# A change to a kernel

A Trainium2 kernel in raw Bass. Each change is traced through the code before it is run; then its result is given, and at the end why.

## The inputs

From the reference program:

~~~python
D_MODEL = 1024
BATCH = 1
SEQ = 256
DEPTH = 1
HEAD_DIM = 64
FOX_HEADS = 8
SWA_HEADS = 8
SWA_KV_HEADS = 2
SWA_GROUP = SWA_HEADS // SWA_KV_HEADS
WINDOW = 128
Q_BLOCK = 128
ROPE_THETA = 10000.0
N_GROUPS = 8
EXPERTS_PER_GROUP = 8
N_EXPERTS = N_GROUPS * EXPERTS_PER_GROUP
TOP_K = 2
D_EXPERT = D_MODEL // 2
MOE_BLOCK = 128
EPS = 1e-6
FOX_W = FOX_HEADS * HEAD_DIM
SWA_W = SWA_HEADS * HEAD_DIM
SWA_KV_W = SWA_KV_HEADS * HEAD_DIM
IN_SPLITS = (FOX_W, FOX_W, FOX_W, FOX_HEADS, SWA_W, SWA_KV_W, SWA_KV_W, D_MODEL, D_MODEL)
N_IN = sum(IN_SPLITS)
SPLIT_POINTS = tuple(int(v) for v in np.cumsum(IN_SPLITS)[:-1])
DEPTH_2 = 2
N_MIXERS = 2
N_MIX_HEADS = 12
W_MIX = N_MIX_HEADS * HEAD_DIM
N_MEM_HEADS = 4
W_MEM = N_MEM_HEADS * HEAD_DIM
N_MEM = 256
GMLP_CHUNK = 128
MOBA_BLOCK = 256
MOBA_TOPK = 3
MOBA_Q_BLOCK = 64
D_FF = int(math.ceil(8 * D_MODEL / 3 / 256) * 256)
ALPHA = (2.0 * DEPTH_2) ** 0.25
BETA = (8.0 * DEPTH_2) ** -0.25
LN_EPS = 1e-5
def setup_inputs(seed=0):
    out = dict(first_inputs(seed))
    for name, value in second_inputs(seed + 1).items():
        if name != "x":
            out[name + "_2"] = value
    return out
def setup_inputs(seed=0):
    import zlib
    import numpy as np
    out = dict(_drawn_inputs(seed))
    spreads = {}
    factors = {'b_gate': 4.441,
     'attn_sinks': 3.377,
     'b_group': 3.717,
     'b_expert': 4.104,
     'a_ln_v_g_2': 94.012,
     'a_ln_v_b_2': 94.418,
     'a_b_s_2': 9.187,
     'mem_2': 2.851,
     'w_mem_kv_2': 2.765}
    for name, (base, spread) in spreads.items():
        noise = np.random.default_rng([zlib.crc32(name.encode()), seed]).standard_normal(out[name].shape)
        drawn = base * np.exp(spread * noise) if base else spread * noise
        out[name] = __import__('jax').numpy.asarray(drawn.astype(out[name].dtype))
    for name, factor in factors.items():
        out[name] = (out[name] * factor).astype(out[name].dtype)
    return out
~~~

## The kernel

This version passes the check below. Parts that the changes do not touch are left out, as marked.

~~~python
import math
import numpy as np
import concourse.bass as bass
from concourse import mybir
F32 = mybir.dt.float32
F32R = mybir.dt.float32r
I32 = mybir.dt.int32
U32 = mybir.dt.uint32
ALU = mybir.AluOpType
ACT = mybir.ActivationFunctionType
X = mybir.AxisListType.X
P = 128
D = 1024
S = 256
KT = D // P
NR = 6
# ... lines 17 to 19 left out
ARENA = 49096
# ... lines 21 to 23 left out
SLOT = 4096
# ... lines 25 to 28 left out
SCALE = 0.125
# ... lines 30 to 36 left out
class Signal:
# ... lines 38 to 41 left out
    def up(self, *points, by=1):
        self.n += by
        for point in points:
            self.at[point] = self.n
        return self.sem, by
    def of(self, point):
        return self.sem, self.at[point] if Signal.counted else self.at.get(point, 0)
    def now(self):
        return self.sem, self.n
    counted = False
class Blank:
    def then_inc(self, *a):
        return self
# ... lines 55 to 61 left out
    def wait_ge(self, sem, value):
        if value > self.seen.get(sem.name, 0):
            self.seen[sem.name] = value
            if self.eng is not None:
                self.eng.wait_ge(sem, value)
    def dma_start(self, *a, **k):
        return BLANK if self.eng is None else self.eng.dma_start(*a, **k)
# ... lines 69 to 79 left out
        self.copy, self.activation = (blank, blank) if eng is None else (eng.copy, eng.activation)
# ... lines 81 to 131 left out
class Psum:
# ... lines 133 to 136 left out
    def take(self, key, signal, point, hold=False):
        i = self.free.pop(0)
        was = self.emptied[i]
        self.emptied[i] = (signal, point)
        if not hold:
            self.free.append(i)
        self.where[key] = i
        return Bank(self.tensors[i], was[0].of(was[1]) if was else (signal.sem, 0))
    def let(self, key):
        self.free.append(self.where[key])
    def copy(self):
        other = Psum(self.tensors)
        other.where = dict(self.where)
        return other
    def of(self, key):
        return self.tensors[self.where[key]]
def by_cols(t, n=S):
    return t[:, 0:KT * n].rearrange("p (c n) -> p c n", c=KT)
# ... lines 155 to 158 left out
def cols(w, at, n=S):
    return (lambda t: by_cols(t, n)), w[:, at:at + n].rearrange("(c p) n -> p c n", p=P), KT * n
# ... lines 161 to 164 left out
class Weights:
    def __init__(self, m, chunks, begin, loaded, s_hi, s_lo, s_used, split=0):
        self.raw_, self.hi_, self.lo_ = m.raw, m.hi, m.lo
        self.chunks, self.begin, self.loaded = chunks, begin, loaded
        self.s_hi, self.s_lo, self.s_used = s_hi, s_lo, s_used
        self.n_hi = self.n_lo = self.split = split
        self.at = 0
    def slot(self, i):
        return (i + self.begin) % NR
    def load(self, sp, i):
        if i >= NR and i - NR >= self.split:
# ... lines 176 to 181 stand in the diff
            act.wait_ge(*self.loaded[self.slot(i)].of(i))
            if i >= NB:
                act.wait_ge(*self.s_used.of(i - NB))
            act.copy(self.hi_[i % NB][:, 0:k], self.raw_[self.slot(i)][:, 0:k]).then_inc(*self.s_hi.up(i))
            self.n_hi = i + 1
    def lower(self, dve, n):
        for i in range(self.n_lo, min(n, len(self.chunks))):
            k = self.chunks[i][2]
            dve.wait_ge(*self.s_hi.of(i))
            dve.tensor_tensor(self.lo_[i % NB][:, 0:k], self.raw_[self.slot(i)][:, 0:k],
                              self.hi_[i % NB][:, 0:k].bitcast(F32), ALU.subtract).then_inc(*self.s_lo.up(i))
            self.n_lo = i + 1
# ... lines 194 to 201 stand in the diff
    def __init__(self, m, chunks, loaded, s_hi, s_lo, s_used):
        self.raw, self.lo, self.hi = m.raw_b, m.lo_b, m.hi_b
        self.chunks, self.loaded = chunks, loaded
        self.s_hi, self.s_lo, self.s_used = s_hi, s_lo, s_used
        self.n_hi = self.n_lo = self.at = 0
    def load(self, sp, i):
        if i >= NRAW:
            sp.wait_ge(*self.s_used.of(i - NRAW))
        view, src, _ = self.chunks[i]
        sp.dma_start(view(self.raw[i % NRAW]), src).then_inc(*self.loaded[i % NRAW].up(i, by=16))
    def upper(self, act, n):
        for i in range(self.n_hi, min(n, len(self.chunks))):
            act.wait_ge(*self.loaded[i % NRAW].of(i))
            if i >= NH:
                act.wait_ge(*self.s_used.of(i - NH))
            act.copy(self.hi[i % NH], self.raw[i % NRAW]).then_inc(*self.s_hi.up(i))
            self.n_hi = i + 1
    def lower_first(self, dve, half, signal):
        k = slice(half * (KT * S // 2), (half + 1) * (KT * S // 2))
        dve.wait_ge(*self.s_hi.of(0))
        dve.tensor_tensor(self.lo[0][:, k], self.raw[0][:, k], self.hi[0][:, k].bitcast(F32),
                          ALU.subtract).then_inc(*signal.up(0))
        self.n_lo = 1
    def lower(self, dve, n):
        for i in range(self.n_lo, min(n, len(self.chunks))):
            dve.wait_ge(*self.s_hi.of(i))
            dve.tensor_tensor(self.lo[i % NRAW], self.raw[i % NRAW], self.hi[i % NH].bitcast(F32),
                              ALU.subtract).then_inc(*self.s_lo.up(i))
            self.n_lo = i + 1
    def get(self, pe, lower=None):
        i = self.at
        self.at += 1
        pe.wait_ge(*(lower or self.s_lo).of(i))
        view = self.chunks[i][0]
        return view(self.hi[i % NH]), view(self.lo[i % NRAW]), i
class Job:
    def __init__(self, m, name, heads, qt, nkt, rows_of, score, value, mask, ready, put, sinks=None):
        self.name, self.heads, self.qt, self.nkt, self.width = name, heads, qt, nkt, P * nkt
        self.score, self.value, self.mask, self.ready, self.put, self.sinks = score, value, mask, ready, put, sinks
        self.nm, self.sm, self.rc = (m.tiny(f"{w}_{name}", heads) for w in ("nm", "sm", "rc"))
# ... lines 242 to 246 left out
    def __init__(self, first, dst, after=()):
        self.first, self.dst, self.after = first, dst, after
# ... lines 249 to 256 left out
def memory_map(nc):
# ... lines 258 to 262 left out
    m.vec, m.x = sb("vec", P), sb("x", 2 * D)
# ... lines 264 to 272 left out
    m.lo = [region(f"lo{i}", CHUNK, None, F32R) for i in range(NB)]
    m.free = m.top
    late = ARENA - 648
# ... lines 276 to 283 left out
    m.hT = [region(f"hT{i}", KT * S, m.free if i == 0 else None, F32R) for i in range(2)]
# ... lines 285 to 293 left out
    m.gates = region("gates", 16 * S, after_pj)
# ... lines 295 to 303 left out
    m.xn = region("xn", 2 * D, at)
# ... lines 305 to 324 left out
    half = KT * S
# ... lines 326 to 366 left out
class Attention:
# ... lines 368 to 387 left out
    def turn_step(self, u):
        first = max(u + 3 + 2, self.hold)
        return min(first, len(self.units) + 4)
def pe_attend(pe, ps, a, ident, fill):
    for step in [*a.steps(), len(a.units) + 4]:
        if step % 2 == 0 and step < len(a.units):
            two = a.units[step:step + 2]
            bs = [ps.take(("score", a.base + step + i), *((a.s_exps if job.mask is None else a.s_masked), a.base + step + i))
# ... lines 396 to 449 left out
def act_attend(act, ps, a, fill):
    for step in [*a.steps(), len(a.units) + 4]:
        if step % 2 == 0 and step < len(a.units):
            for u in range(step, min(step + 2, len(a.units))):
# ... lines 454 to 456 left out
                src = p3
                if job.mask is None:
                    src = ps.of(("score", a.base + u))[:, 0:nh * w].rearrange("p (h k) -> p h k", h=nh)
# ... lines 460 to 462 left out
                for i, h in enumerate(hs):
                    last = act.activation(p3[:, i, :], src[:, i, :], ACT.Exp, bias=job.nm[:, h:h + 1],
                                          scale=SCALE if job.mask is None else 1.0, accum_out=job.sm[:, h:h + 1])
# ... lines 466 to 471 left out
        for job, k in a.ripe(step):
            h0, nh = job.groups[k]
            n = a.out_at[job.name, k]
            h3, _ = pair(job.put.dst)
# ... lines 476 to 478 left out
def dve_attend(dve, ps, a, fill):
    for step in [*a.steps(), len(a.units) + 4]:
        if step % 2 == 0 and step < len(a.units):
            for u in range(step, min(step + 2, len(a.units))):
# ... lines 483 to 493 left out
                else:
                    if u >= 4:
                        dve.wait_ge(*a.s_p_turned.of(a.base + u - 4))
                    dve.scalar_tensor_tensor(p3, s3, SCALE, job.mask.unsqueeze(1).broadcast_to([P, nh, w]), ALU.mult,
                                             ALU.add).then_inc(*a.s_masked.up(a.base + u))
# ... lines 499 to 501 left out
                    else:
# ... lines 503 to 506 left out
                        if a.last(u):
                            dve.wait_ge(*a.s_peak.now())
                            dve.tensor_tensor(job.rc, job.sinks[:, 0:job.heads], job.nm, ALU.add).then_inc(
# ... lines 510 to 520 left out
        for job, k in a.ripe(step):
# ... lines 522 to 528 left out
            dve.tensor_tensor(l3[at], ps.of(("o turned", n))[:, 0:nh * 64].rearrange("p (c s) -> p c s", s=P),
                              h3[at].bitcast(F32), ALU.subtract).then_inc(*a.s_o_lo.up(n, (job.name, k)))
        if 0 <= step - 3 < len(a.units) and a.last(step - 3):
            u = step - 3
            job, _ = a.units[u]
            rc = job.rc
            dve.wait_ge(*a.s_exps.of(a.base + u))
            if job.sinks is not None:
                dve.tensor_tensor(job.sm, job.sm, rc, ALU.add).then_inc(*a.s_masked.up(("sum", a.base + u)))
# ... lines 538 to 549 left out
class Program:
# ... lines 551 to 557 left out
        self.sp = Lane(nc.sync if live else None)
        self.lanes = (self.pe, self.act, self.dve, self.pool, self.sp)
        self.ps = Psum(m.banks)
        self.first_plan()
        self.round_plan()
        self.last_plan()
    def first_plan(self):
        m, s, T = self.m, self.s, self.T
        w_in = T["w_in"][0]
        chunks = [cols(w_in, S * i) for i in range(6)] + [cols(w_in, 1536, 264), cols(w_in, 1800), cols(w_in, 2056)]
        chunks += [cols(w_in, 2312 + S * i) for i in range(8)]
        chunks += [short(T[n][0], c) for n in ("w_proj_fox", "w_proj_swa") for c in (0, 512)]
        chunks += [rows(T["w_out"][0], c) for c in (0, 2, 4, 6)]
        self.w_a = Weights(m, chunks, -len(chunks) % NR, s.ring_a, s["hi"], s["lo"], s["used"])
        self.g8, self.bfb, self.sinkb, self.inv, self.d8 = (
            m.tiny(n, k) for n, k in (("g8", 8), ("bfb", 8), ("sinkb", 8), ("inv", 32), ("d8", 8)))
        self.warm_in, self.warm_out, self.posf = m.tiny("warm_in"), m.tiny("warm_out"), m.tiny("posf", 2)
        self.pj3, self.vf3 = (w.rearrange("p (t n) -> p t n", t=2) for w in (m.pj, m.vf))
        qT3, kT3, qs3 = (w.rearrange("p (c s) -> p c s", s=S) for w in (m.qT, m.kT, m.qsT))
        def fox_score(h, qt, width):
            r = rows64(h % 2)
            return [(qT3[r, h // 2, qt * P:(qt + 1) * P], kT3[r, h // 2, 0:width]),
                    (m.cq[r, qt * P:(qt + 1) * P], m.ckv[r, h, 0:width])]
# ... lines 581 to 588 left out
                     m.m_swa[:, P:] if qt == 0 else m.m_swa[:, :], lambda: [(s["rot_out"], "k")], Put(4, m.oT),
                     sinks=self.sinkb) for qt in range(2)]
        self.mix = Attention(s, "", (m.pb_a, m.ptb_a, m.osb_a), jobs, 0, 0, hold=7)
        self.mix.s_sink = s["sink"]
        self.attended = self.mix.end - 1
    def sp_first(self):
# ... lines 595 to 601 stand in the diff
                     (T["ln_ffn_b_2"], 16), (T["final_norm"], 8)):
            flat = {1: lambda: w, 2: lambda: w.rearrange("a d -> (a d)"),
                    3: lambda: w.rearrange("a b d -> (a b d)")}[len(w.shape)]()
            sp.dma_start(m.vrow[n:n + k, :], flat.rearrange("(a p) -> a p", p=P)).then_inc(*s["vrow"].up("all", by=16))
            n += k
        sp.dma_start(m.pos_i[:, :], T["positions"][0].rearrange("(t p) -> p t", p=P),
                     allow_slow_non_contiguous=True).then_inc(*s["pos"].up("in", by=16))
        sp.dma_start(self.bfb, T["b_forget"][0].partition_broadcast(P)).then_inc(*s["biases"].up("all", by=16))
        sp.dma_start(self.sinkb, T["attn_sinks"][0].partition_broadcast(P)).then_inc(*s["biases"].up("all", by=16))
        for dst, src in ((m.wr3[:, :, 0:8], T["w_group"][0].rearrange("(p c) n -> p c n", c=KT)),
# ... lines 612 to 615 left out
            sp.dma_start(dst, src).then_inc(*s["router"].up("all", by=16))
        for i in range(NR, len(self.w_a.chunks)):
            self.w_a.load(sp, i)
        self.load_m(sp, 0)
        def free(i):
            lo, hi = m.big_at[i], m.big_at[i] + SLOT
            n = len(self.w_a.chunks)
            for k in range(NR + 2 * NB):
                if k * CHUNK < hi and (k + 1) * CHUNK > lo:
                    if k < NR:
                        sp.wait_ge(*s["lo"].of(max(c for c in range(n) if self.w_a.slot(c) == k)))
                    else:
                        sp.wait_ge(*s["used"].of(max(c for c in range(n) if c % NB == (k - NR) % NB)))
# ... lines 629 to 635 left out
        for t in range(2):
            sp.dma_start(m.kvmem[:, t * D:(t + 1) * D], T["mem_2"][0, t * P:(t + 1) * P, :]).then_inc(
                *s["mem"].up("all", by=16))
# ... lines 639 to 643 left out
    def pool_first(self):
# ... lines 645 to 683 left out
        pool.wait_ge(*s["xn_turned"].of(KT - 2))
# ... lines 685 to 693 left out
                               compare_op=ALU.not_equal, fill=1.0, base=0, pattern=[[-1, 8]],
                               channel_multiplier=1).then_inc(*own.up("ck"))
    def across(self, w, src, name, evicted, ready):
        pe = self.pe
        wh, wl, i = w.get(pe)
        sh, sl = pair(src)
# ... lines 700 to 705 stand in the diff
                last = pe.mm3(b.t[:, j * S:(j + 1) * S], wh[:, c, n], wl[:, c, n], sh[:, c, :], sl[:, c, :],
                              c + j == 0, c + j == KT)
        last.then_inc(*w.s_used.up(i, name))
    def down(self, w, src, name, evicted, ready):
        pe = self.pe
        wh, wl, i = w.get(pe)
        sh, sl = pair(src)
        b = self.ps.take(name, evicted, name)
        pe.wait_ge(*b.was)
        for c in range(KT):
            pe.wait_ge(*ready[0].of((ready[1], c // 2)))
            for t in range(2):
                at = slice(t * P, (t + 1) * P)
# ... lines 719 to 721 left out
    def onto(self, w, banks, src, name, emptied, ready, c0, begin, end, tag=None, between=None):
        pe = self.pe
        wh, wl, i = w.get(pe)
        sh, sl = pair(src)
        sides = [(t, h) for t in range(2) for h in range(2)]
        order = [(c, t, h) for t, h in sides for c in range(2)] if end else [(c, t, h) for c in range(2) for t, h in sides]
        for c, t, h in order:
            if len(banks) < 4:
                banks.append(self.ps.take((name, len(banks)), emptied, (name, len(banks)), hold=True))
# ... lines 731 to 733 left out
            n, half = slice(t * P, (t + 1) * P), slice(h * 512, (h + 1) * 512)
            last = pe.mm3(banks[2 * t + h].t[:, :], sh[:, c0 + c, n], sl[:, c0 + c, n], wh[:, c, half], wl[:, c, half],
# ... lines 736 to 740 left out
                    between()
            elif (c, t, h) == order[-1]:
                last.then_inc(*w.s_used.up(i, (name, "chunk", tag)))
    def pe_first(self):
        pe, ps, m, s, w = self.pe, self.ps, self.m, self.s, self.w_a
        b = ps.take("an", s["vec"], "attn")
# ... lines 747 to 753 stand in the diff
                b3 = bs[c // 2].t[:, :].rearrange("p (c s) -> p c s", c=2)
                for i in range(2):
                    last = pe.transpose(b3[:, i, t * P:(t + 1) * P], m.xn3[:, t, (c + i) * P:(c + i + 1) * P],
                                        m.ident[:, :])
                if t == 1:
                    last.then_inc(*s["xn_turned"].up(c))
        hT = (s["hT"], "lo")
        for n in ("q0", "q1"):
            self.across(w, m.hT, n, s["evicted"], hT)
        b = ps.take("vec", s["vec"], "all")
# ... lines 764 to 766 left out
        for n in ("k0", "k1"):
            self.across(w, m.hT, n, s["evicted"], hT)
        for n in ("v0", "v1"):
            self.down(w, m.hT, n, s["evicted"], hT)
        wh, wl, i = w.get(pe)
        sh, sl = pair(m.hT)
        for t in range(2):
            b = ps.take(("pf", t), s["evicted"], ("pf", t))
            pe.wait_ge(*b.was)
            for c in range(KT):
                at = slice(t * P, (t + 1) * P)
                last = pe.mm3(b.t[:, 0:264], sh[:, c, at], sl[:, c, at], wh[:, c, :], wl[:, c, :], c == 0, c == KT - 1)
            last.then_inc(*(s["used"].up(("pf", 0)) if t == 0 else s["used"].up(i, ("pf", 1))))
        for n in ("p0", "p1"):
            self.down(w, m.hT, n, s["evicted"], hT)
        def gate(i):
            return lambda: self.across(w, m.hT, ("gate", i), s["evicted"], hT)
        gate(0)()
        b = ps.take("forget", s["forget"], "all")
# ... lines 786 to 858 left out
        bs = [ps.take(("mem", c), s["memT"], c) for c in range(0, KT, 2)]
        for t in range(2):
            pe.wait_ge(*s["mem"].of("all"))
            for c in range(0, KT, 2):
                pe.wait_ge(*bs[c // 2].was)
# ... lines 864 to 887 left out
    def pe_gather(self, q, k0, s_gathered, s_xe):
        pe, ps, m = self.pe, self.ps, self.m
        xr4 = m.xr.rearrange("p (t k n) -> p t k n", t=2, k=8)
        s3 = m.sel[q % 2].rearrange("p (t n) -> p t n", t=2)
        b = ps.take(("xe", q, k0), s_xe, (q, k0))
# ... lines 893 to 898 left out
    def pe_turn_g(self, q):
        pe, ps, m, s = self.pe, self.ps, self.m, self.s
        g3 = m.gsel[q % 2].rearrange("p (t n) -> p t n", t=2)
        b = ps.take(("gselT", q), s["m_gselT"], q)
# ... lines 903 to 910 left out
    def act_first(self):
        act, ps, m, s, w = self.act, self.ps, self.m, self.s, self.w_a
        junk = m.gates[:, 0:D]
        act.dma_start(m.vrow_a[0:8, :], self.T["attn_norm"][0].rearrange("(a p) -> a p", p=P)).then_inc(
            *s["vrow_a"].up("in", by=16))
        self.act_warm(ACT.Sqrt)
        for t in range(2):
            ss, r1 = m.tiny(f"ss_a{t}"), m.tiny(f"r1_a{t}")
            act.wait_ge(*s[f"x{t}"].of("in"))
# ... lines 920 to 930 stand in the diff
        at = [0]
        def split(n=NB):
            w.upper(act, at[0] + n)
            at[0] += 1
        for i in range(2):
            split()
# ... lines 937 to 952 left out
        act.activation(az, az, ACT.Exp, scale=-1.0).then_inc(*s["rope_act"].up("exp"))
# ... lines 954 to 958 left out
        def gate(i):
            def go():
                split()
                act.wait_ge(*s["vec"].of("all"))
                act.wait_ge(*s["used"].of(("gate", i)))
                for h in range(2):
                    n = 2 * i + h
                    last = act.activation(m.gates[:, n * S:(n + 1) * S], ps.of(("gate", i))[:, h * S:(h + 1) * S],
                                          ACT.Identity, bias=m.vec[:, n:n + 1])
# ... lines 968 to 972 left out
        for r in (0, 64):
            act.activation(m.cq[r:r + 8, :], ps.of("forget")[r:r + 8, 0:S], ACT.Copy, scale=8.0).then_inc(
# ... lines 975 to 977 left out
        def rotated():
# ... lines 979 to 983 left out
            act.copy(m.ksT, ps.of(("rot", "k"))[:, 0:S]).then_inc(*s["rot_out"].up("k"))
        def sigmoids():
            act.wait_ge(*s["evicted"].now())
            for i in range(2):
                at_ = slice(i * 8 * S, (i + 1) * 8 * S)
                act.activation(m.gates[:, at_], m.gates[:, at_], ACT.Sigmoid).then_inc(*s["sigmoid"].up(i))
# ... lines 990 to 992 left out
        for i in range(2):
            split()
            for j in (0, 2):
                at_ = slice((4 * i + j) * S, (4 * i + j + 2) * S)
                act.wait_ge(*s["gated"].of(("sum", i, j)))
                act.copy(m.mT[0][:, at_], m.gates[:, 8 * S:][:, at_]).then_inc(*s["mT_hi"].up((i, j), "all"))
# ... lines 999 to 1001 left out
        for t in range(2):
# ... lines 1003 to 1005 left out
            self.copy_x(act.copy, t, t)
# ... lines 1007 to 1010 left out
        for t in range(2):
            act.wait_ge(*s["rms_dve"].of(("scale", "h", t)))
            act.activation(xr4[:, t].rearrange("p k n -> p n k"), m.x3[:, t, :].rearrange("p (n k) -> p n k", k=8),
                           ACT.Identity, scale=m.tiny(f"r2_h{t}")).then_inc(*s["xr"].up(t))
        self.act_warm(ACT.Exp)
        memT3 = m.memT.rearrange("p (c s) -> p c s", c=KT)
        for c in range(0, KT, 2):
            act.wait_ge(*s["mem_turned"].of(c))
            act.copy(memT3[:, c:c + 2, :], ps.of(("mem", c))[:, :].rearrange("p (c s) -> p c s", c=2)).then_inc(
                *s["memT"].up(c))
        act.wait_ge(*s["route"].of("sh"))
        act.activation(self.route["eg"], self.route["sh"], ACT.Exp).then_inc(*s["route_act"].up("eg"))
        act.wait_ge(*s["route"].of("dif"))
        act.activation(self.route["e2"], self.route["dif"], ACT.Exp).then_inc(*s["route_act"].up("e2"))
    def copy_x(self, copy, t, h):
        done = self.copied(t, h)
# ... lines 1027 to 1056 stand in the diff
        dve.tensor_copy(m.vec[:, 88:96], ps.of("an")[:, 0:8]).then_inc(*s["vec"].up("attn"))
# ... lines 1058 to 1071 stand in the diff
            at[0] += 1
        split()
        split()
        dve.wait_ge(*s["vec_turned"].of("all"))
        dve.tensor_copy(m.vec[:, 0:88], ps.of("vec")[:, 0:88]).then_inc(*s["vec"].up("all"))
        for i in range(7):
# ... lines 1078 to 1081 left out
        dve.tensor_tensor(z.rearrange("p (t h) -> p t h", t=2), self.pj3[:, :, 0:8],
                          self.bfb.unsqueeze(1).broadcast_to([P, 2, 8]), ALU.add).then_inc(*s["lf"].up("z"))
# ... lines 1084 to 1086 left out
        dve.tensor_scalar(az, az, 1.0, None, ALU.add).then_inc(*s["lf"].up("plus"))
        dve.wait_ge(*s["rope_act"].of("ln"))
        dve.scalar_tensor_tensor(lf, z, 0.0, az, ALU.min, ALU.subtract).then_inc(*s["lf"].up("lf"))
# ... lines 1090 to 1100 left out
        dve.tensor_scalar(rn, ang, 1.0 / (2 * math.pi), rnd_, ALU.mult, ALU.add).then_inc(*rope.up("turns"))
        dve.wait_ge(*rope.now())
        dve.tensor_scalar(rn, rn, -rnd_, None, ALU.add).then_inc(*rope.up("whole"))
        c1v, c2v = 6.28125, 0.001934051513671875
        for cv in (c1v, c2v, 2 * math.pi - c1v - c2v):
            dve.wait_ge(*rope.now())
            dve.scalar_tensor_tensor(ang, rn, -cv, ang, ALU.mult, ALU.add).then_inc(*rope.up(("rest", cv)))
# ... lines 1108 to 1111 left out
        dve.tensor_scalar(ang, ang, math.pi / 2, None, ALU.add).then_inc(*rope.up("quarter"))
# ... lines 1113 to 1115 left out
        dve.tensor_tensor(ang, ang, rn, ALU.add).then_inc(*rope.up("under"))
# ... lines 1117 to 1127 left out
        tmp = [w_[:, 0:320].rearrange("p (h d) -> p h d", h=10) for w_ in (m.osb_a[0], *m.pb_a[0:3])]
        dve.wait_ge(*s["rope_act"].of("sin"))
        dve.wait_ge(*s["evicted"].of("p1"))
        for t in range(2):
# ... lines 1132 to 1139 left out
            dve.tensor_tensor(tmp[3], hv[:, :, 0:32], si, ALU.mult).then_inc(*rope.up(("products", t)))
# ... lines 1141 to 1150 left out
        def fox_part(i):
            split()
            dve.wait_ge(*s["sigmoid"].of(1))
            for j in (0, 2):
                at_ = slice((4 * i + j) * S, (4 * i + j + 2) * S)
                dve.wait_ge(*s["used"].of(("on", 0, i, j)))
                dve.tensor_tensor(m.gates[:, at_], m.gates[:, at_], ps.of(("on", 0, i, j))[:, :], ALU.mult).then_inc(
# ... lines 1158 to 1164 left out
        for i in range(2):
            split()
            for j in (0, 2):
# ... lines 1168 to 1171 left out
                dve.tensor_tensor(gs, gs, ps.of(("on", 1, i, j))[:, :], ALU.mult).then_inc(
                    *s["gated"].up(("read", 1, i, j)))
                dve.wait_ge(*s["gated"].now())
                dve.tensor_tensor(gs, gs, m.gates[:, at_], ALU.add).then_inc(*s["gated"].up(("sum", i, j)))
                h, l = (z_[:, at_] for z_ in m.mT)
                dve.wait_ge(*s["mT_hi"].of((i, j)))
                dve.tensor_tensor(l, gs, h.bitcast(F32), ALU.subtract).then_inc(*s["mT"].up(2 * i + j // 2, "all"))
# ... lines 1179 to 1183 left out
        def add(t, h):
            xs = m.x3[:, t, h * 512:(h + 1) * 512]
            dve.wait_ge(*s["used"].of(("x1", 2 * t + h)))
            dve.tensor_tensor(xs, ps.of(("x1", 2 * t + h))[:, :], xs, ALU.add).then_inc(
                *s["x_attended"].up(("x1", 2 * t + h)))
        lg3 = m.lg.rearrange("p (t n) -> p t n", t=2)
        def biased(t):
            dve.wait_ge(*s["logits"].of(t))
            dve.scalar_tensor_tensor(lg3[:, t, :], ps.of(("logits", t))[:, 0:72], r[t], m.brt, ALU.mult,
                                     ALU.add).then_inc(*s["route"].up(("lg", t)))
# ... lines 1194 to 1206 left out
    def dve_mean(self, tag, t):
        dve, m, s = self.dve, self.m, self.s
        dve.wait_ge(*s["rms_act"].of(("sum", tag, t)))
        dve.tensor_scalar(m.tiny(f"r1_{tag}{t}"), m.tiny(f"ss_{tag}{t}"), 1.0 / D, EPS, ALU.mult, ALU.add).then_inc(
            *s["rms_dve"].up(("mean", tag, t)))
    def dve_scale(self, tag, t):
# ... lines 1213 to 1215 left out
        dve.reciprocal(r2, m.tiny(f"r1_{tag}{t}")).then_inc(*s["rms_dve"].up(("scale", tag, t)))
# ... lines 1217 to 1240 left out
    def round_plan(self):
# ... lines 1242 to 1246 left out
        chunks = []
# ... lines 1248 to 1268 left out
    def load_m(self, sp, i):
        view, src = self.chunks_m[i]
        ring, k = self.s.ring_m, self.slot_m(i)
        if k < NS:
            sp.dma_start(view(self.m.big[k]), src).then_inc(*ring[k].up(i, by=16))
        else:
            for j in range(2):
                n = slice(j * SLOT // 2, (j + 1) * SLOT // 2)
                sp.dma_start(self.own[j], src[:, n]).then_inc(*ring[k].up(i, by=16))
# ... lines 1278 to 1285 left out
        for _ in range(4):
# ... lines 1287 to 1293 left out
    def dve_route(self):
        dve, ps, m, s, v = self.dve, self.ps, self.m, self.s, self.route
# ... lines 1296 to 1320 left out
        dve.tensor_reduce(v["es"], v["tmp"].rearrange("p (a g) -> p a g", g=8), X, ALU.add).then_inc(*route.up("es"))
# ... lines 1322 to 1332 left out
        dve.scalar_tensor_tensor(v["eid3"], v["gif"].unsqueeze(2).broadcast_to([P, 2, 2]), 8.0, v["tif3"], ALU.mult,
                                 ALU.add).then_inc(*route.up("eid"))
# ... lines 1335 to 1340 left out
        dve.tensor_tensor(v["A3"], pick4[:, :, 0, :], pick4[:, :, 1, :], ALU.add).then_inc(*route.up("A"))
        dve.tensor_tensor(v["sh"], lg3[:, :, 0:8], v["top3"][:, :, 0:1].broadcast_to([P, 2, 8]), ALU.subtract).then_inc(
            *route.up("sh"))
        dve.tensor_tensor(v["dif"], v["top3e"][:, :, 1], v["top3e"][:, :, 0], ALU.subtract).then_inc(*route.up("dif"))
        dve.wait_ge(*route.of("A"))
        dve.wait_ge(*s["count"].of("places"))
        dve.scalar_tensor_tensor(v["pos"], ps.of("count")[:, 0:128], -float(FAR), v["Am"], ALU.add, ALU.mult).then_inc(
# ... lines 1348 to 1358 left out
        dve.tensor_reduce(rfl, cap8, X, ALU.add).then_inc(*done.up("sum"))
# ... lines 1360 to 1362 left out
        dve.tensor_reduce(v["se"], v["eg"], X, ALU.add).then_inc(*route.up("se"))
        own()
        dve.wait_ge(*s["route_act"].of("e2"))
        dve.scalar_tensor_tensor(v["gt3"][:, :, 0], v["e2"], 1.0, v["se"], ALU.add, ALU.mult).then_inc(*route.up("sum"))
# ... lines 1367 to 1369 left out
        dve.tensor_tensor(v["gt3"][:, :, 1], v["gt3"][:, :, 0], v["e2"], ALU.mult).then_inc(*route.up("gates"))
# ... lines 1371 to 1374 left out
        dve.tensor_tensor(v["G3"], ga4[:, :, 0, :], ga4[:, :, 1, :], ALU.add).then_inc(*route.up("G"))
# ... lines 1376 to 1397 left out
        dve, ps, m = self.dve, self.ps, self.m
# ... lines 1399 to 1408 left out
        sp, s, m = self.sp, self.s, self.m
# ... lines 1410 to 1412 left out
    def pe_round(self):
        pe, ps, m, s = self.pe, self.ps, self.m, self.s
# ... lines 1415 to 1445 left out
        def first(hb, xe):
# ... lines 1447 to 1460 left out
        for q in range(NQ):
# ... lines 1462 to 1467 left out
            for hb in (h1, h3):
# ... lines 1469 to 1478 left out
                last.then_inc(*used.up(*chunk, ("up", q, hb is h3)))
# ... lines 1480 to 1528 left out
    def act_round(self):
        act, ps, m, s = self.act, self.ps, self.m, self.s
        act.wait_ge(*s["rounds"].of("all"))
        for q in range(NQ):
# ... lines 1533 to 1537 left out
            for i in ([0] if q == 0 else []) + ([q + 1] if q + 1 < NQ else []):
# ... lines 1539 to 1541 left out
                act.copy(m.gselT[i % 2], ps.of(("gselT", i))[:, 0:S]).then_inc(*s["m_gselT"].up(i))
# ... lines 1543 to 1545 left out
            act.copy(m.gT, ps.of(("hT", q))[:, :]).then_inc(*s["m_hT"].up(q))
            if q in (1, 2):
                km, vm = (z[:, (q - 1) * 512:q * 512] for z in (m.kmem, m.vmem))
                act.wait_ge(*s["m_used"].of(("km", q - 1)))
                act.copy(km, ps.of(("km", q - 1))[:, :]).then_inc(*s["m_kv_out"].up(("k", q - 1)))
                act.wait_ge(*s["m_used"].of(("mem", q - 1)))
                act.copy(vm, ps.of(("vm", q - 1))[:, :]).then_inc(*s["m_kv_out"].up(("v", q - 1)))
            if q + 1 < NQ:
                self.act_y(q, s["m_y"])
    def act_y(self, q, s_y):
        act, ps, m, s = self.act, self.ps, self.m, self.s
        for h in range(2):
# ... lines 1558 to 1560 left out
            act.copy(m.ys[q % 2][:, h * 512:(h + 1) * 512], ps.of(("y", q, h))[:, :]).then_inc(*s_y.up((q, h), q))
    def dve_round(self):
        dve, ps, m, s = self.dve, self.ps, self.m, self.s
        dve.wait_ge(*s["rounds"].of("all"))
        def combine(q):
            for t in range(2):
                for h in range(2):
# ... lines 1568 to 1571 left out
                    dve.tensor_tensor(xs, ps.of(("combine", q, t, h))[:, :], xs, ALU.add).then_inc(
# ... lines 1573 to 1600 left out
    def between_rounds(self):
        nc, pe, act, dve, ps, m, s, v = self.nc, self.pe, self.act, self.dve, self.ps, self.m, self.s, self.route
# ... lines 1603 to 1611 left out
        for i, (t, h) in enumerate(((0, 0), (0, 1), (1, 0), (1, 1))):
# ... lines 1613 to 1615 left out
            dve.tensor_tensor(xs, ps.tensors[others[i]][:, :], xs, ALU.add).then_inc(*s["r_x"].up((t, h)))
# ... lines 1617 to 1626 left out
        self.ps = Psum(m.banks)
        dve.tensor_scalar(v["pos"], v["pos"], -float(CAP), None, ALU.add).then_inc(*s["r_pos"].up("next"))
# ... lines 1629 to 1636 left out
    def last_plan(self):
# ... lines 1638 to 1640 left out
        chunks = []
# ... lines 1642 to 1677 left out
    def sp_last(self):
        sp, m, s, T, w = self.sp, self.m, self.s, self.T, self.w_b
        for i in range(NRAW):
# ... lines 1681 to 1683 left out
            if i == 0:
                sp.wait_ge(*s["m_used"].of(NS))
                sp.dma_start(m.g_fin, T["final_norm"].partition_broadcast(P)).then_inc(*s["g_fin"].up("in", by=16))
        sp.wait_ge(*s["m_used"].of(("up", NQ - 1, True)))
        for dst, src in ((m.lvg, T["a_ln_v_g_2"][0]), (m.lvb, T["a_ln_v_b_2"][0])):
            sp.dma_start(dst, src.partition_broadcast(P)).then_inc(*s["lv"].up("all", by=16))
# ... lines 1690 to 1698 left out
        for i in range(NRAW, len(w.chunks)):
            w.load(sp, i)
            if i in gains:
                n, gain, bias = gains[i]
# ... lines 1703 to 1706 left out
                sp.dma_start(m.gb[0], gain.partition_broadcast(P)).then_inc(*s["gain"].up(n, by=16))
                sp.dma_start(m.gb[1], bias.partition_broadcast(P)).then_inc(*s["bias"].up(n, by=16))
        for j, (t, h) in enumerate(((0, 0), (0, 1), (1, 0), (1, 1))):
            n = slice(h * 512, (h + 1) * 512)
            sp.wait_ge(*s["x_b"].of((4, t, h)))
            sp.dma_start(T["out"][0, t * P:(t + 1) * P, n], m.x3[:, t, n]).then_inc(*s[f"out{j}"].up("out", by=16))
        for j in range(4):
            sp.wait_ge(*s[f"out{j}"].of("out"))
    def pe_last(self):
        pe, ps, m, s, w = self.pe, self.ps, self.m, self.s, self.w_b
# ... lines 1717 to 1726 left out
        def rows_tile(b, wh, wl, n, t, midway=None):
# ... lines 1728 to 1735 left out
        def lead(n, three):
            got = []
            for k, (name, evicted) in enumerate(three):
# ... lines 1739 to 1741 left out
                rows_tile(b.t, wh, wl, n, 0, (lambda: turn(n, 1)) if k == 2 else
                          (lambda: pe.wait_ge(*w.s_lo.of(0))) if n + k == 0 else None)
# ... lines 1744 to 1763 left out
        def onto_tile(wl_, banks, src, name, c0, t, begin, end, ready):
# ... lines 1765 to 1768 left out
            for c, h in order:
# ... lines 1770 to 1776 left out
                half = slice(h * 512, (h + 1) * 512)
# ... lines 1778 to 1784 left out
        def onto(banks, src, name, c0, begin, ready):
            wh, wl, i = w.get(pe)
            onto_tile((wh, wl), banks, src, name, c0, 0, begin, False, ready)
            onto_tile((wh, wl), banks, src, name, c0, 1, begin, False, ready).then_inc(*s["used_b"].up(i))
        def tail(n, banks, name, parts):
            got = []
            def first():
                src, c0, ready = parts[len(got)]
# ... lines 1793 to 1798 left out
            def rest():
                while len(got) < len(parts):
                    first()
                for k, (src, c0, ready) in enumerate(parts):
                    wl_, i = got[k]
                    end = k == len(parts) - 1
                    onto_tile(wl_, banks, src, name, c0, 1, False, end, ready).then_inc(
                        *s["used_b"].up(i, *([(name, 3)] if end else [])))
                    if k == 1 and n < 4:
                        turn(n, 0)
# ... lines 1809 to 1818 left out
        def ffn(layer):
# ... lines 1820 to 1825 left out
            for i in range(2, self.n_f):
# ... lines 1827 to 1830 left out
                if i < self.n_f - 1:
                    src, _, ready = part(i - 2)
# ... lines 1833 to 1876 left out
        first, rest = tail(3, banks1, ("mix", 1), [(cat, c0, outs) for c0 in (0, 2, 4)])
# ... lines 1878 to 1881 left out
    def act_last(self):
        act, ps, m, s, w = self.act, self.ps, self.m, self.s, self.w_b
        at = [0]
        def split(n=NH):
# ... lines 1886 to 1893 left out
        def evict(name, dst, tiles=False):
            src = ps.of(name)[:, :]
            act.wait_ge(*s["used_b"].of(name))
            act.copy(dst, src.rearrange("p (t n) -> p t n", t=2) if tiles else src).then_inc(*s["evicted_b"].up(name))
# ... lines 1898 to 1902 left out
        def upper_f(layer, i):
            if i < 2:
                act.wait_ge(*s["f_turned"].of((layer, i)))
                act.copy(m.fT[i][0], ps.of(("ft", layer, i))[:, :]).then_inc(*s["f_hi"].up((layer, i)))
                return
            act.wait_ge(*s["f"].of(("u", layer, i)))
            act.copy(m.fT[i % 3][0], m.sg[i % 2]).then_inc(*s["f_hi"].up((layer, i)))
# ... lines 1910 to 1949 left out
        def root_x(t):
            r1 = m.tiny(f"r1_z{t}")
            act.wait_ge(*s["rms_last"].of(("sum", t)))
            act.activation(r1, r1, ACT.Sqrt, scale=1.0 / D).then_inc(*s["root"].up((0, t)))
# ... lines 1954 to 1984 left out
        for i in range(0, 12, 4):
            at_ = slice((i // 2) * S, (i // 2 + 2) * S)
            act.wait_ge(*s["mixed"].of(("product", i)))
            act.copy(m.catT[0][:, at_], m.vg[:, at_]).then_inc(*s["mix_hi"].up(i))
# ... lines 1989 to 1993 left out
        def heads(name, i):
            dst = {"q": m.qb, "k": m.kb}
# ... lines 1996 to 2009 left out
    def dve_last(self):
        dve, ps, m, s, w = self.dve, self.ps, self.m, self.s, self.w_b
        at = [0]
        def split(n=NH):
            w.lower(dve, at[0] + n)
            at[0] += 1
        def lower_x(n, t, halves=(0, 1)):
            for h in halves:
# ... lines 2018 to 2020 left out
                dve.tensor_tensor(xl[:, blocks[0], blocks[1]],
                                  ps.of(("z", n, t, h))[:, :].rearrange("p (c s) -> p c s", c=4),
                                  xh[:, blocks[0], blocks[1]].bitcast(F32), ALU.subtract).then_inc(
                                      *s["xT"].up((n, t, h)))
        def normed(n, t, name):
            stat = s["stat"]
            st, ag, r1, r2 = (m.tiny(f"{k}_{n}{t}", c) for k, c in (("st", 12), ("ag", 2), ("r1", 1), ("r2", 1)))
            for h in range(2):
# ... lines 2029 to 2031 left out
                dve.scalar_tensor_tensor(zs, xs, ALPHA, ps.of((name, 2 * t + h))[:, :], ALU.mult, ALU.add).then_inc(
# ... lines 2033 to 2056 left out
        def lower_f(layer, i):
            src = ps.of(("ft", layer, i))[:, :] if i < 2 else m.sg[i % 2]
# ... lines 2059 to 2140 left out
        for _ in range(3):
# ... lines 2142 to 2170 left out
        for _ in range(4):
# ... lines 2172 to 2249 left out
~~~

## The check

Each version is built for the chip and then run in the instruction-level simulator with its race detector on. The run must end, and the outputs must be finite and agree with the reference within bounds. A version can fail by a data race, a semaphore race, a deadlock, NaN or inf, wrong values, a read of memory that it has not written, or a refusal by the build. The simulator fills memory that was never written with NaN and refuses most reads of bytes that still belong to an earlier tile.

## Change 1, to the kernel above

~~~diff
--- before.py
+++ after.py
@@ -176,6 +176,25 @@
             sp.wait_ge(*self.s_lo.of(i - NR))
         view, src, _ = self.chunks[i]
         sp.dma_start(view(self.raw_[self.slot(i)]), src).then_inc(*self.loaded[self.slot(i)].up(i, by=16))
+    def load_first(self, sp):
+        _, src, _ = self.chunks[0]
+        for h in range(2):
+            dst = by_cols(self.raw_[self.slot(0)])
+            k = slice(h * KT // 2, (h + 1) * KT // 2)
+            sp.dma_start(dst[:, k], src[:, k]).then_inc(*self.loaded[self.slot(0)].up((0, h), by=16))
+    def half(self, h):
+        return slice(h * KT * S // 2, (h + 1) * KT * S // 2)
+    def upper_first(self, act, h):
+        act.wait_ge(*self.loaded[self.slot(0)].of((0, h)))
+        k = self.half(h)
+        act.copy(self.hi_[0][:, k], self.raw_[self.slot(0)][:, k]).then_inc(*self.s_hi.up((0, h)))
+        self.n_hi = 1
+    def lower_first(self, dve, h):
+        dve.wait_ge(*self.s_hi.of((0, h)))
+        k = self.half(h)
+        dve.tensor_tensor(self.lo_[0][:, k], self.raw_[self.slot(0)][:, k], self.hi_[0][:, k].bitcast(F32),
+                          ALU.subtract).then_inc(*self.s_lo.up((0, h), *([0] if h else [])))
+        self.n_lo = 1
     def upper(self, act, n):
         for i in range(self.n_hi, min(n, len(self.chunks))):
             k = self.chunks[i][2]
@@ -194,8 +213,7 @@
     def get(self, pe, view=None):
         i = self.at
         self.at += 1
-        if i >= self.split:
-            pe.wait_ge(*self.s_lo.of(i))
+        pe.wait_ge(*self.s_lo.of(i or (0, 0)))
         view = view or self.chunks[i][0]
         return view(self.hi_[i % NB]), view(self.lo_[i % NB]), i
 class Stream:
@@ -595,7 +613,8 @@
         sp, m, s, T = self.sp, self.m, self.s, self.T
         for t in range(2):
             sp.dma_start(m.x3[:, t, :], T["x"][0, t * P:(t + 1) * P, :]).then_inc(*s[f"x{t}"].up("in", by=16))
-        for i in range(NR):
+        self.w_a.load_first(sp)
+        for i in range(1, NR):
             self.w_a.load(sp, i)
         n = 0
         for w, k in ((T["b_gate"], 16), (T["ln_mix_g_2"], 16), (T["ln_mix_b_2"], 16), (T["ln_ffn_g_2"], 16),
@@ -700,6 +719,8 @@
         b = self.ps.take(name, evicted, name)
         pe.wait_ge(*b.was)
         for c in range(KT):
+            if c == KT // 2:
+                pe.wait_ge(*w.s_lo.of(i))
             pe.wait_ge(*ready[0].of((ready[1], c // 2)))
             for j in range(2):
                 n = slice(j * P, (j + 1) * P)
@@ -747,7 +768,7 @@
         pe.wait_ge(*s["pool_a"].of("ident"))
         pe.wait_ge(*s["vrow_a"].of("in"))
         pe.transpose(b.t[:, 0:8], m.vrow_a[0:8, :], m.ident[0:8, 0:8]).then_inc(*s["vec_turned"].up("attn"))
-        bs = [ps.take(("xn", c), s["hT"], ("w", c // 2)) for c in range(0, KT, 2)]
+        bs = [ps.take(("xn", c), s["hT"], ("lo", c // 2)) for c in range(0, KT, 2)]
         for t in range(2):
             pe.wait_ge(*s["xn"].of(t))
             for c in range(0, KT, 2):
@@ -920,11 +941,16 @@
             act.activation(junk, m.x3[:, t, :], ACT.Square, accum_out=ss).then_inc(*s["rms_act"].up(("sum", "a", t)))
             act.wait_ge(*s["rms_dve"].of(("mean", "a", t)))
             act.activation(r1, r1, ACT.Sqrt).then_inc(*s["rms_act"].up(("root", "a", t)))
-        w.upper(act, 1)
+        w.upper_first(act, 0)
+        act.wait_ge(*s["vec"].of("attn"))
         for c in range(0, KT, 2):
-            n = c // 2 % 2
-            act.wait_ge(*s["hT"].of(("w", c // 2)))
-            act.copy(m.hT[0][:, c * S:(c + 2) * S], m.gates[:, n * 2 * S:(n + 1) * 2 * S]).then_inc(*s["hT_hi"].up(c // 2))
+            if c == 2:
+                w.upper_first(act, 1)
+            act.wait_ge(*s["xn_turned"].of(c))
+            for k in range(c, c + 2):
+                last = act.activation(m.hT[0][:, k * S:(k + 1) * S], ps.of(("xn", c))[:, (k - c) * S:(k - c + 1) * S],
+                                      ACT.Identity, scale=m.vec[:, 88 + k:89 + k])
+            last.then_inc(*s["hT_hi"].up(c // 2))
         def evict(name, dst, src):
             act.wait_ge(*s["used"].of(name))
             act.copy(dst, src).then_inc(*s["evicted"].up(name))
@@ -1027,30 +1053,6 @@
         (self.act if t == h else self.dve).wait_ge(*self.s["h2_turned"].of((t, h)))
         copy(self.m.h2T4[:, t, 4 * h:4 * h + 4, :],
              self.ps.of(("h2", t, h))[:, :].rearrange("p (c s) -> p c s", c=4)).then_inc(*done.up((t, h)))
-    def dve_split(self, dst, gain, off, tmp, turned, s_hi, s_w, name, midway=None):
-        dve, m = self.dve, self.m
-        late = None
-        def rest():
-            g, l, w, h = late
-            dve.wait_ge(*s_hi.of(g if name is None else (name, g)))
-            dve.tensor_tensor(l, w, h.bitcast(F32), ALU.subtract).then_inc(
-                *s_w.up(("lo", g) if name is None else (name, g)))
-        for c in range(0, KT, 2):
-            g = c // 2
-            w = tmp[:, g % 2 * 2 * S:(g % 2 + 1) * 2 * S]
-            src = turned(c)
-            for i in range(2):
-                of = 0.0 if off is None else m.vec[:, off + c + i:off + c + i + 1]
-                last = dve.tensor_scalar(w[:, i * S:(i + 1) * S], src[:, i * S:(i + 1) * S],
-                                         m.vec[:, gain + c + i:gain + c + i + 1], of, ALU.mult, ALU.add)
-            last.then_inc(*s_w.up(("w", g) if name is None else (name, "w", g)))
-            if late:
-                rest()
-            h, l = (z[:, c * S:(c + 2) * S] for z in dst)
-            late = (g, l, w, h)
-            if midway and c == 2:
-                midway()
-        rest()
     def dve_first(self):
         dve, ps, m, s, w = self.dve, self.ps, self.m, self.s, self.w_a
         dve.wait_ge(*s["vec_turned"].of("attn"))
@@ -1058,14 +1060,17 @@
         for t in range(2):
             r2 = self.dve_rms("a", t)
             dve.tensor_scalar(m.xn3[:, t, :], m.x3[:, t, :], r2, None, ALU.mult).then_inc(*s["xn"].up(t))
-        def turned(c):
-            dve.wait_ge(*s["xn_turned"].of(c))
-            if c == 0:
-                dve.wait_ge(*s["vec"].now())
-            if c >= 4:
-                dve.wait_ge(*s["hT"].of(("lo", c // 2 - 2)))
-            return ps.of(("xn", c))
-        self.dve_split(m.hT, 88, None, m.gates, turned, s["hT_hi"], s["hT"], None, lambda: w.lower(dve, 1))
+        w.lower_first(dve, 0)
+        dve.wait_ge(*s["vec"].now())
+        for c in range(0, KT, 2):
+            if c == 2:
+                w.lower_first(dve, 1)
+            dve.wait_ge(*s["hT_hi"].of(c // 2))
+            for k in range(c, c + 2):
+                h, l = (z[:, k * S:(k + 1) * S] for z in m.hT)
+                last = dve.scalar_tensor_tensor(l, ps.of(("xn", c))[:, (k - c) * S:(k - c + 1) * S],
+                                                m.vec[:, 88 + k:89 + k], h.bitcast(F32), ALU.mult, ALU.subtract)
+            last.then_inc(*s["hT"].up(("lo", c // 2)))
         at = [0]
         def split(n=NB):
             w.lower(dve, at[0] + n)
~~~

### Trace

1. The diff, hunk by hunk.
 - `Weights` gains `load_first`, `half`, `upper_first` and `lower_first`. These touch chunk 0 in `raw_[slot(0)]`, `hi_[0]`, `lo_[0]`, `loaded[slot(0)]`, `s_hi` and `s_lo`.
 - `get` waits for `s_lo` at `(0, 0)` when i is 0, and at i otherwise.
 - `sp_first` issues chunk 0 as two DMAs, then chunks 1 to 5.
 - `across` adds a wait on `s_lo.of(i)` at c = 4.
 - `pe_first` names `("lo", c // 2)` as the point that empties the four "xn" banks.
 - `act_first` uses `upper_first` and writes `hT[0]` from PSUM with a gain from `vec`.
 - `dve_split` goes.
 - `dve_first` uses `lower_first` and writes `hT[1]` with `scalar_tensor_tensor`.

2. Slot arithmetic for `load_first`. The chunks are 6 + 1 + 2 + 8 + 4 + 4 = 25, so `begin` is -25 % 6 = 5 and `slot(0)` is 5. The chunk is 8 by 256 = 2048 columns. Half 0 is c 0 to 3, columns 0 to 1023; half 1 is columns 1024 to 2047. `half(h)` gives the same ranges as `dst[:, k]`, so the converted columns match the loaded ones. Chunk 6 is the next in slot 5.

3. Semaphore values of `loaded[slot(0)]`. In `load_first`, `.then_inc(*self.loaded[self.slot(0)].up((0, h), by=16))` runs twice on one Signal: point (0, 0) is 16 and (0, 1) is 32. Both DMAs are issued back to back by `sp`, with no wait between them, so both are in flight on one semaphore. Then `upper_first(act, 0)` does `act.wait_ge(*self.loaded[self.slot(0)].of((0, h)))`, a wait for 16.

4. Question: can 16 be reached before half 0 has landed? The Trainium skill's DMA page says that a DMA's 16 increments come from engines that finish independently, that two DMAs on one issuing engine are not completed in FIFO order, and that with two DMAs in flight on one semaphore a wait for the first's count can pass on the second's early completions. Example: 10 increments from half 0 and 6 from half 1 make 16 while six engines still write half 0. The ACT copy would then read columns of `raw_` that have not arrived. Nothing else orders it: the preceding ACT waits concern `pool_a`, `x0`, `x1` and `rms_dve`, which use other Signals. The wait for 32 by `upper_first(act, 1)` is sound, since it needs all increments.

5. How other repeated increments are waited for. `s["biases"].up("all", by=16)`, `s["router"]` and `s["vrow"]` reuse one point, so `of("all")` is the final total. `load_m` puts two halves under the same point `i`, again the total. Inputs needed separately have their own Signals: `s[f"x{t}"]`. Only the new (0, 0) is an intermediate total with a second DMA in flight. The suspicion of step 4 stands: different increments can meet this wait.

6. Reuse of the slot by chunk 6. `load(sp, 6)` waits for `s_lo.of(0)`; `lower_first` registers 0 only with h = 1, value 2. By then both halves were read by ACT (through `s_hi`) and DVE. Chunk 6's wait is 48, with no earlier DMA in flight on slot 5. This one closes.

7. `s_hi` and `s_lo`. Point (0, 0) is 1 and (0, 1) is 2; chunk 1 gives 3. ACT alone raises `s_hi`, DVE alone raises `s_lo`, and those queues are strict FIFO by the skill's PSUM page. `n_hi` and `n_lo` are 1, so `upper` and `lower` begin with chunk 1. PE's `get` at i = 0 waits for 1; at c = 4 `across` waits for `s_lo.of(0)` = 2 before reading columns from 1024 on. For later chunks that wait repeats one already seen and the Lane drops it.

8. The "xn" banks. For c = 0, 2, 4, 6 ACT waits `xn_turned.of(c)`, reads the bank's two halves with scale columns 88 + c and 89 + c, and raises `hT_hi`. DVE waits for that group's `hT_hi` and then reads the same bank; so ACT and DVE do not read one bank at once. ACT's next group lies in the next bank. PE reuse waits for `("lo", c // 2)`, after the DVE read, which itself follows the ACT read.

9. Operands. ACT waits `vec.of("attn")` before using the gain, which DVE wrote as its first instruction. `scalar_tensor_tensor` has one PSUM tensor, one SBUF tensor and a `[P, 1]` scalar, and computes x·g − h with a distinct output `hT[1]`. Both outputs are SBUF. This is legal and gives the low part.

10. Removed waits. The old `("w", g)` points and the `gates` staging protected `m.gates` columns; the new path stages nothing there. Whether an omitted line still calls `dve_split` is not visible, and no printed line does.

11. Deadlock walk. DVE: vec, rms, `xn`, `lower_first(0)`, which needs only ACT's first half; ACT gets there after rms. ACT's group 0 needs the transposes, which need `xn`. At c = 2 ACT does the second half before group 1, and DVE waits for it after group 0, which ACT has already issued. No cycle appears.

12. Weighing. Values, banks, slot reuse and progress close. What remains is step 4: the wait for 16 on `loaded[5]`, with 32 increments on the way from two unordered DMAs. The ambiguity is in the program whatever the timing, and a possible stale read of `raw_` is only its consequence. The forecast is that the detector reports a semaphore race at `upper_first`'s wait for half 0.

Verdict before the run: it fails with a semaphore race (chance of passing: 9 in 100).

### Result

The version failed with a semaphore race.

~~~text
SemaphoreRace: Activation (I-1882) waits for semaphore $105 s_a_ring5 >= 16, which can be met by SP (I-1660) (incremented it to 16) and also by SP (I-1661) (incremented it to 32): on hardware the wait may pass after either.
~~~

## Trying a fix

Step 4 found this fault: Activation's wait for s_a_ring5 >= 16 is the one for half 0, I-1660 and I-1661 are the two halves' DMAs. The halves need different semaphores; moving half 1 to chunk 1's, waited for at its total, keeps both in flight.

~~~diff
--- before.py
+++ after.py
@@ -182,9 +182,9 @@
             dst = by_cols(self.raw_[self.slot(0)])
             k = slice(h * KT // 2, (h + 1) * KT // 2)
-            sp.dma_start(dst[:, k], src[:, k]).then_inc(*self.loaded[self.slot(0)].up((0, h), by=16))
+            sp.dma_start(dst[:, k], src[:, k]).then_inc(*self.loaded[self.slot(h)].up((0, h), by=16))
     def half(self, h):
         return slice(h * KT * S // 2, (h + 1) * KT * S // 2)
     def upper_first(self, act, h):
-        act.wait_ge(*self.loaded[self.slot(0)].of((0, h)))
+        act.wait_ge(*self.loaded[self.slot(h)].of(h or (0, 0)))
         k = self.half(h)
         act.copy(self.hi_[0][:, k], self.raw_[self.slot(0)][:, k]).then_inc(*self.s_hi.up((0, h)))
~~~

Ring 5 gets 16 from half 0; chunk 6 raises it to 32 only after `s_lo.of(0)`. Ring 0 gets half 1 and chunk 1, and ACT waits for their total, 32; chunk 7 adds to it only after `s_lo.of(1)`. No semaphore is new and no DMA waits on ACT, so no cycle arises. The risk left is a fault in omitted lines, such as another user of `m.gates` that relied on the removed waits. Chance of passing: 85 in 100.

The patched version passed the check.

The run confirms that the race is gone and that no other fault shows; it was not run on a chip. The patch cures the fault but adds more order than needed: ACT's half 1 conversion, and so its second `hT[0]` group, also waits for chunk 1. The forecast's "no DMA waits on ACT" is false in general: from chunk 6 on, loads wait for `s_lo`, which follows ACT's copy. The first six chunks' loads have no such wait.

## Why change 1 failed

The rule is the one in the Trainium skill's DMA page: up to 16 engines post their +1 independently, so two DMAs in flight on one semaphore can fill the first one's count before it has landed. A chip could be harmed too; the page tells of such stale reads on trn2. Before the change `load` issued chunk 0 as one DMA, and the next DMA on that ring waited for `s_lo.of(0)`, so its count could come from nothing else.

The trace in hindsight. The forecast before the first run was right. Step 4, on the values of step 3, decided it.

One step is false on a small point. Step 9 says that DVE wrote `vec` "as its first instruction"; in `dve_first` a wait on `vec_turned` comes before that `tensor_copy`.

The patched version's pass supports steps 7, 8, 9 and 11 in the simulator: the semaphore values, the PSUM reads, the operands and the progress. Step 10 rested partly on left-out lines.

To carry over. When one load is split into DMAs issued back to back so that a consumer can start on the first part, check every increment of the semaphore that the wait for that part does not count. Each must be ordered after the wait, or after the increments that the wait counts. Parts that are in flight together on one semaphore have no such order, so there only a wait for the total of all of them is safe.
